# A change to a kernel

A Trainium2 kernel in Tile. Each change is traced through the code before it is run; then its result is given, and at the end why.

## The inputs

From the reference program:

~~~python
D_MODEL = 1024
BATCH = 1
SEQ = 512
DEPTH = 1
DEC_BATCH = 1
DEC_SEQ = 2048
PAST_LEN = 128
HEAD_DIM = 64
DIFF_HEADS = D_MODEL // (4 * HEAD_DIM)
DIFF_VDIM = 2 * HEAD_DIM
DIFF_WIDTH = DIFF_HEADS * DIFF_VDIM
SWA_HEADS = D_MODEL // (2 * HEAD_DIM)
SWA_KV_HEADS = SWA_HEADS // 4
SWA_GROUP = SWA_HEADS // SWA_KV_HEADS
SWA_WIDTH = SWA_HEADS * HEAD_DIM
MIX_WIDTH = DIFF_WIDTH + SWA_WIDTH
WINDOW = 128
BLOCK = 128
QBLOCK = 128
N_EXPERTS = 16
EXPERT_FF = 1024
CAPACITY_FACTOR = 2
ROPE_THETA = 10000.0
EPS = 1e-6
W_DQ = DIFF_HEADS * 2 * HEAD_DIM
W_DK = DIFF_HEADS * 2 * HEAD_DIM
W_DV = DIFF_WIDTH
W_SQ = SWA_HEADS * HEAD_DIM
W_SK = SWA_KV_HEADS * HEAD_DIM
W_SV = SWA_KV_HEADS * HEAD_DIM
IN_WIDTH = W_DQ + W_DK + W_DV + W_SQ + W_SK + W_SV
kernel_name = "hymba_diff_band_gqa_expert_choice_encoder"
_drawn_inputs = setup_inputs
def setup_inputs(seed: int = 0) -> dict:
    key = jax.random.key(seed)
    ks = jax.random.split(key, 24)
    f32 = jnp.float32
    nrm = lambda k, shape, s: jax.random.normal(k, shape, f32) * s
    gain = lambda k, shape: 1.0 + 0.05 * jax.random.normal(k, shape, f32)
    return {
        "x_prompt": nrm(ks[0], (BATCH, SEQ, D_MODEL), 1.0),
        "x_sample": nrm(ks[1], (DEC_BATCH, DEC_SEQ, D_MODEL), 1.0),
        "attn_norm": gain(ks[2], (DEPTH, D_MODEL)),
        "w_in": nrm(ks[3], (DEPTH, D_MODEL, IN_WIDTH), D_MODEL ** -0.5),
        "diff_q_norm": gain(ks[4], (DEPTH, HEAD_DIM)),
        "diff_k_norm": gain(ks[5], (DEPTH, HEAD_DIM)),
        "lambda_q1": nrm(ks[6], (DEPTH, HEAD_DIM), 0.1),
        "lambda_k1": nrm(ks[7], (DEPTH, HEAD_DIM), 0.1),
        "lambda_q2": nrm(ks[8], (DEPTH, HEAD_DIM), 0.1),
        "lambda_k2": nrm(ks[9], (DEPTH, HEAD_DIM), 0.1),
        "diff_subln": gain(ks[10], (DEPTH, DIFF_VDIM)),
        "swa_q_norm": gain(ks[11], (DEPTH, HEAD_DIM)),
        "swa_k_norm": gain(ks[12], (DEPTH, HEAD_DIM)),
        "swa_sink": nrm(ks[13], (DEPTH, SWA_HEADS), 0.5),
        "w_out": nrm(ks[14], (DEPTH, MIX_WIDTH, D_MODEL), MIX_WIDTH ** -0.5),
        "ffn_norm": gain(ks[15], (DEPTH, D_MODEL)),
        "w_router": nrm(ks[16], (DEPTH, D_MODEL, N_EXPERTS), D_MODEL ** -0.5),
        "w_gate": nrm(ks[17], (DEPTH, N_EXPERTS, D_MODEL, EXPERT_FF), D_MODEL ** -0.5),
        "w_up": nrm(ks[18], (DEPTH, N_EXPERTS, D_MODEL, EXPERT_FF), D_MODEL ** -0.5),
        "w_down": nrm(ks[19], (DEPTH, N_EXPERTS, EXPERT_FF, D_MODEL), EXPERT_FF ** -0.5),
    }
def setup_inputs(seed=0):
    import zlib
    import numpy as np
    out = dict(_drawn_inputs(seed))
    spreads = {}
    factors = {'lambda_q1': 87.24,
     'lambda_k2': 100.924,
     'swa_q_norm': 6.672,
     'swa_k_norm': 8.0,
     'swa_sink': 8.0,
     'lambda_k1': 3.313}
    for name, (base, spread) in spreads.items():
        noise = np.random.default_rng([zlib.crc32(name.encode()), seed]).standard_normal(out[name].shape)
        drawn = base * np.exp(spread * noise) if base else spread * noise
        out[name] = __import__('jax').numpy.asarray(drawn.astype(out[name].dtype))
    for name, factor in factors.items():
        out[name] = (out[name] * factor).astype(out[name].dtype)
    return out
~~~

## The kernel

This version passes the check below. Parts that the changes do not touch are left out, as marked.

~~~python
import math
from contextlib import ExitStack
import concourse.bass as bass
import concourse.tile as tile
from concourse import mybir
from concourse.masks import make_identity
F32 = mybir.dt.float32
F32R = mybir.dt.float32r
BF = mybir.dt.bfloat16
I32 = mybir.dt.int32
AF = mybir.ActivationFunctionType
OP = mybir.AluOpType
AX = mybir.AxisListType.X
PSUM = bass.MemoryType.PSUM
DRAM = bass.MemoryType.DRAM
P = 128
D = 1024
KD = D // P
HD = 64
NS, NP = 16, 4
NB = NS + NP
T = NB * P
HEADS = 4
E = 16
CS, CP = 256, 64
NTOK = CS + CP
FF = 1024
# ... lines 28 to 31 left out
class Plan:
# ... lines 33 to 37 left out
        for name, n, key in s.listed(ring):
# ... lines 39 to 45 left out
        for name, n, key in s.listed(ring):
# ... lines 47 to 60 left out
    def run(s):
        n = len(s.ops)
        after = [[] for _ in range(n)]
# ... lines 64 to 68 left out
        for i in range(n):
            if not left[i]:
                wait.setdefault(s.ops[i][0], []).append(i)
        order = []
        for _ in range(n):
# ... lines 74 to 84 left out
            for j in after[i]:
# ... lines 86 to 88 left out
                if not left[j]:
                    wait.setdefault(s.ops[j][0], []).append(j)
        for t, i in sorted(order):
            s.ops[i][2](*s.ops[i][3])
def hybrid_encoder_kernel(tc, a, out_s, out_p):
    nc = tc.nc
    ctx = ExitStack()
    def pool(stack, name, bufs=1, space=None, side=None):
        if space is DRAM:
            return stack.enter_context(tc.tile_pool(name=name, bufs=bufs, space=space))
        kw = {} if space is None else {"space": space}
        if side is not None:
            kw["side"] = side
        return stack.enter_context(tc.tile_pool(name=name, bufs=bufs, reuse_waits="tile", **kw))
    with ctx:
# ... lines 104 to 112 left out
        n2s_d = dram.tile([NS * P, D], F32, name="n2s_d")
        n2p_d = dram.tile([NP * P, D], F32, name="n2p_d")
# ... lines 115 to 117 left out
        ident = cst.tile([P, P], F32, name="ident")
        ones = cst.tile([P, P], BF, name="ones")
        tri = cst.tile([P, P], BF, name="tri")
# ... lines 121 to 124 left out
        iota_s = cst.tile([P, CS], BF, name="iota_s")
        iota_p = cst.tile([P, 2 * CP], BF, name="iota_p")
# ... lines 127 to 133 left out
        def split_w(hi, lo, raw, gain=None):
            if gain is None:
                nc.scalar.activation(hi, raw, AF.Copy)
                nc.vector.tensor_sub(lo, raw, hi.bitcast(F32))
            else:
                nc.scalar.activation(hi, raw, AF.Copy, scale=gain)
                nc.vector.scalar_tensor_tensor(lo, raw, gain, hi.bitcast(F32), op0=OP.mult, op1=OP.subtract)
        def mm3(out, xh, xl, wh, wl, start, stop):
            nc.tensor.matmul(out, xh, wh, start=start, stop=False)
            nc.tensor.matmul(out, xh, wl, start=False, stop=False)
            nc.tensor.matmul(out, xl, wh, start=False, stop=stop)
        def posblk(b):
            return b if b < NS else b - NS
        with ExitStack() as st:
# ... lines 148 to 164 left out
                return [(p or xsp).tile([P, KD, P], F32R, name=f"x{c}", bufs=1 if p else 2) for c in "hl"]
# ... lines 166 to 181 left out
                raw = wr.tile([P, 4, 512], F32, name="wraw")
# ... lines 183 to 190 left out
                    t = xtp.tile([P, NS, HD], F32, name="cs", tag="xtok")
# ... lines 192 to 244 left out
                hl = wk.tile([P, HEADS, 2, P], F32R, name="hl")
# ... lines 246 to 279 left out
            Z, R, X = {}, {}, {}
# ... lines 281 to 503 left out
                sm = SM[b, h] = smp.tile([P, 3 * P], F32, name="sm", bufs=7)
# ... lines 505 to 538 left out
                    PT[b, c] = ptp.tile([P, 2, 3, 2, P], F32R, name="pt")
# ... lines 540 to 590 left out
            def at(dt, f, *args):
                events.append((clock[0] + dt, len(events), f, args))
            def tick(dt):
                clock[0] += dt
                while True:
                    due = [e for e in events if e[2] is not None and e[0] <= clock[0]]
                    if not due:
                        return
                    e = min(due, key=lambda e: e[:2])
                    events[e[1]] = (e[0], e[1], None, None)
                    e[2](*e[3])
# ... lines 602 to 619 left out
            def band_ops(b, h):
                c, g, odd = h // 2, h // 4, h % 2
                s, m, t, pt, po, o = (b, h, "s"), (b, h, "m"), (b, h, "t"), (b, c, "pt"), (b, g, "po"), (b, g, "o")
# ... lines 623 to 677 left out
        wrw = pool(ctx, "wrE", 2, side="right")
# ... lines 679 to 682 left out
        with ExitStack() as st:
# ... lines 684 to 718 left out
            class Unit:
# ... lines 720 to 732 left out
                def q(u, j):
                    c, half = divmod(j, 2)
# ... lines 735 to 744 left out
                def exp(u, j):
                    c, half = divmod(j, 2)
                    if j == 0:
                        u.pr = {}
                        u.sm = wk.tile([P, 2, 2], F32, name="csum")
                    if half == 0:
                        u.pr[c] = pp.tile([P, NS * P], F32, name=f"p{c}", bufs=3 - c)
                    nc.scalar.activation(u.pr[c][:, half * 1024:(half + 1) * 1024], u.S.pop(j), AF.Exp,
                                         bias=u.mx[:, c, 2:], scale=SCALE, accum_out=u.sm[:, c, half:half + 1])
                def sums(u):
                    u.r = wk.tile([P, 2], F32, name="cr")
                    nc.vector.tensor_add(u.r, u.sm[:, :, 0], u.sm[:, :, 1])
                    u.ratio()
# ... lines 758 to 770 left out
                def t(u, g):
                    u.pt = ps1.tile([P, 4, P], F32, name="cpt")
# ... lines 773 to 828 left out
            class Prompt(Unit):
# ... lines 830 to 842 left out
                def exp(u):
                    u.pr = [pp.tile([P, NP * P], F32, name=f"p{c}") for c in range(2)]
# ... lines 845 to 861 left out
            def load_wo(c, h):
                raw = wo_raw[c, h] = wrw.tile([P, 2048], F32, name="wraw")
# ... lines 864 to 886 left out
                return [mxp.tile([P, KD, P], F32R, name=f"mt{c}") for c in "hl"]
# ... lines 888 to 895 left out
            def first_split(i):
                src = first["t"] if i < 2 else MX[0][1]
                hi, lo = (t[:, i // 2 * 4:i // 2 * 4 + 4] for t in MT[0])
# ... lines 899 to 908 left out
            H, N2, NT_, MT, MX, RT, first = ({} for _ in range(7))
# ... lines 910 to 916 left out
            def plan_values(h):
                pl.op(-1, "load", 5, load_values, h, w=[("v", h)], ring=("vd", 2, ("v", h)))
            stream = [(h, i) for h in range(HEADS) for i in range(NS // 4)]
            plan_queries(*stream.pop(0))
            plan_keys(0)
            plan_values(0)
            plan_queries(*stream.pop(0))
            plan_keys(1)
            late = NS * (HEADS - 1)
            for h in range(HEADS):
                for i in range(NS):
                    if h * NS + i == late + NS - 3:
                        pl.op(-1, "load", 2, first_mx, w=["mx"], r=[("st", late + j) for j in range(4)])
                        pl.op(late + NS - 4, "pe", 0.44, first_t, r=["mx"], w=["mt"], ring=("t", 1, "mt"))
                        for j, (e, d) in enumerate((("act", 0.5), ("dve", 0.6), ("act", 0.6), ("pool", 1.25))):
                            pl.op(late + NS - 4, e, d, first_split, j, r=["mx", "mt"] + [("ms", j - 1)] * (j % 2), w=[("ms", j)])
                    Unit(h * NS + i, h, i).plan(pl)
                    if i % 4 == 3 and stream:
                        plan_queries(*stream.pop(0))
# ... lines 936 to 939 left out
            for c in range(2):
                for h in range(2):
                    raw = ("wr", c, h)
                    pl.op(-1, "load", 3, load_wo, c, h, w=[raw], ring=("wr", 2, raw))
                    for k in range(0 if c else 4):
                        hi, n = ("wh", h, k), late + 4 + 4 * h + k
                        pl.op(n, "act", 0.6, split_wo_h, c, h, k, r=[raw, ("wh", 0, 0)], w=[hi], ring=None if h + k else ("kd0", 1, hi))
                        pl.op(n, "pool", 1.25, split_wo_l, c, h, k, nc.gpsimd, r=[raw, hi], w=[("wl", h, k)])
            for k in range(KD):
                pl.op(late + NS + 8, "pe", 0.64, first_out, k, r=[("wl", 1, 3), ("ms", 3 if k > 3 else 1)], w=["out"],
                      ring=None if k else ("s", 3, "out"))
            pl.op(late + NS + 8, "dve", 0.6, first_add, r=["out", "mx"])
            pl.run()
        affs = keep.tile([P, NS, E], F32, name="affs")
        affp = keep.tile([P, NP, E], F32, name="affp")
        slots = keep.tile([P, NS, E], F32, name="slots")
        slotp = keep.tile([P, NP, E], F32, name="slotp")
        auxs = keep.tile([P, NS, E, 5], BF, name="auxs")
        auxp = keep.tile([P, NP, E, 5], BF, name="auxp")
        tk = pool(ctx, "topk", side="right")
        bits = 3
        nj = (1 << bits) - 1
        steps = tk.tile([P, 30 // bits, nj], I32, name="steps")
        def choose(aff, slot, nb, C, nm):
# ... lines 964 to 971 stand in the diff
            base = wk.tile([P, nj, E], I32, name="base" + nm, bufs=1)
            nc.vector.memset(th, 0)
            cf = cand.bitcast(F32)
            def over(x):
                return x[:, None, :].to_broadcast([P, nj, E])
            for i in range(30 // bits):
                bit = 30 - bits * (i + 1)
                step = steps[:, i, :, None].to_broadcast([P, nj, E])
                if i == 0:
                    nc.vector.tensor_tensor(cand, over(th), step, op=OP.bitwise_or)
                else:
                    nc.vector.tensor_tensor(cand, over(r), base, op=OP.bitwise_or)
                nc.vector.tensor_tensor(cmp, aff[:, None].to_broadcast([P, nj, nb, E]),
                                        cf[:, :, None, :].to_broadcast([P, nj, nb, E]), op=OP.is_ge)
                if i:
                    nc.vector.tensor_tensor(th, th, r, op=OP.bitwise_or)
                if bit:
# ... lines 989 to 995 stand in the diff
                with nc.allow_low_precision(reason="sums of at most seven equal powers of two are exact"):
                    nc.vector.tensor_reduce(r, t.rearrange("p j e -> p e j"), axis=AX, op=OP.add)
            nc.vector.tensor_tensor(th, th, r, op=OP.bitwise_or)
            thb = th.bitcast(F32)[:, None, :].to_broadcast([P, nb, E])
# ... lines 1000 to 1063 stand in the diff
            wp = pool(st, "wD")
            wk = pool(st, "wkD", 2)
# ... lines 1066 to 1074 stand in the diff
                for k in range(4):
                    nc.tensor.transpose(pt[:, k, :], mx[0][:, k * P:(k + 1) * P], ident)
                split_w(hi[:, :4], lo[:, :4], pt)
                nc.scalar.activation(hi[:, 4:], mx[1], AF.Copy)
                nc.gpsimd.tensor_sub(lo[:, 4:], mx[1], hi[:, 4:].bitcast(F32))
                return hi, lo
            def slow(b):
                return NS <= b < NB - 1
            def split_n(b):
                src = N2[b]
                pt = ps.tile([P, KD, P], F32, name="dpt")
                for k in range(KD):
                    nc.tensor.transpose(pt[:, k, :], src[:, k * P:(k + 1) * P], ident)
                hi = wk.tile([P, KD, P], F32R, name="nth", bufs=1)
                lo = wk.tile([P, KD, P], F32R, name="ntl", bufs=1)
                split_w(hi, lo, pt)
                NT_[b] = hi, lo
            def where(b):
                return (out_s, n2s_d, b, affs) if b < NS else (out_p, n2p_d, b - NS, affp)
            def outproj(b, c):
                mh, ml = MT[b]
                cs = slice(c * 512, (c + 1) * 512)
                o = ps.tile([P, 512], F32, name="do", bufs=2)
                for k in range(KD):
                    mm3(o, mh[:, k, :], ml[:, k, :], wo[c][:, 0, k], wo[c][:, 1, k], k == 0, k == KD - 1)
                    tick(1)
                h = H[b]
                nc.vector.tensor_add(h[:, cs], o, h[:, cs])
            def norm2(b):
                out, n2d, r, aff = where(b)
# ... lines 1105 to 1111 stand in the diff
                if slow(b):
                    nc.scalar.activation(n2, h, AF.Copy, scale=s[:, 2:3])
# ... lines 1114 to 1139 stand in the diff
                nc.vector.tensor_scalar(sm[:, 1:2], sm[:, 0:1], -1.0, None, op0=OP.mult)
                nc.scalar.activation(lg, lg, AF.Exp, bias=sm[:, 1:2], accum_out=sm[:, 2:3])
                nc.vector.reciprocal(sm[:, 3:4], sm[:, 2:3])
                nc.vector.tensor_scalar(aff[:, r, :], lg, sm[:, 3:4], None, op0=OP.mult)
            bcast_row(ffn_g, a["ffn_norm"], D)
            nc.sync.dma_start(wrr, a["w_router"].rearrange("(k p) e -> p k e", p=P))
            for h in range(2):
                for k in range(4):
# ... lines 1148 to 1153 stand in the diff
                    try:
                        next(gens[0])
                    except StopIteration:
                        gens.pop(0)
            for h in range(2):
                load_prompt(h)
# ... lines 1160 to 1166 stand in the diff
                    load_res(b + 1)
                if b == 0:
                    for j in range(HEADS * NP):
                        at(14 + 18 * j, lambda j=j: Prompt(0, j // NP, j % NP).start())
                    for h in range(2, HEADS):
                        at(72 * h - 50, load_prompt, h)
                if b == NS + 1:
                    rest.close()
                    wsp = pool(ctx, "wsE", 3, side="right")
# ... lines 1176 to 1194 stand in the diff
                tick(1)
# ... lines 1196 to 1264 stand in the diff
            def first_turn(x, q):
                if q < 4:
                    pt = ps.tile([P, 2, 2 * P], F32, name="pt0", tag=f"gu{q % 2}")
                    ks, ts = slice(2 * q, 2 * q + 2), slice(0, 2 * P)
                else:
                    pt = ps.tile([P, KD, CP], F32, name="pt0", tag="dn")
                    ks, ts = slice(0, KD), slice(2 * P, NT)
                for i, k in enumerate(range(ks.start, ks.stop)):
                    for gi, (t0, n) in enumerate(groups):
# ... lines 1274 to 1281 stand in the diff
                pt = ps.tile([P, 512], F32, name="pt", bufs=1)
                for gi, (t0, n) in enumerate(groups):
# ... lines 1284 to 1316 stand in the diff
                        fs = slice((f % 4) * 512, (f % 4 + 1) * 512)
                        if gi < 2:
                            ts = slice(gi * P, (gi + 1) * P)
                            mm3(p, x.hh[:, f, ts], x.hl[:, f, ts], wh[:, fs], wl[:, fs], f == 0, f == KD - 1)
                        else:
# ... lines 1322 to 1386 stand in the diff
    v = {k: np.asarray(x) for k, x in inputs.items()}
    x = np.ascontiguousarray(np.concatenate([v["x_sample"][0], v["x_prompt"][0]], axis=0))
    w_in = v["w_in"][0]
    a = {"x": x}
    a["xT"] = x.reshape(NB, P, KD, P).transpose(0, 3, 2, 1)
    a["w_in"] = w_in[:, :2048].reshape(KD, P, 4, 512).transpose(2, 1, 0, 3)
    a["w_in_kv"] = w_in[:, 2048:].reshape(KD, P, 256).transpose(1, 0, 2)
    for n in ("attn_norm", "diff_q_norm", "diff_k_norm", "lambda_q1", "lambda_k1", "lambda_q2", "lambda_k2",
              "diff_subln", "swa_q_norm", "swa_k_norm", "swa_sink", "w_out", "ffn_norm", "w_router"):
        a[n] = v[n][0]
    a["attn_norm"] = a["attn_norm"].reshape(KD, P).T
    gu = np.stack([v["w_gate"][0], v["w_up"][0]], axis=0)
    a["w_gu"] = gu.reshape(2, E, KD, P, FF // P, P).transpose(1, 4, 3, 0, 2, 5).reshape(E, FF // P, P, 2048)
    a["w_dn"] = v["w_down"][0].reshape(E, 2, 4, P, 2, 512).transpose(0, 4, 1, 3, 2, 5).reshape(E, 2, 2, P, 2048)
    inv = (np.float32(1.0) / (10000.0 ** (np.arange(0, HD, 2) / HD)).astype(np.float32)).astype(np.float32)
    ang = np.arange(NS * P, dtype=np.float32)[:, None] * inv[None, :]
    ang = np.concatenate([ang, ang], axis=-1).astype(np.float64)
    sgn = np.where(np.arange(HD) < HD // 2, -1.0, 1.0)
    cs = np.stack([np.cos(ang), np.sin(ang) * sgn]).astype(np.float32)
    a["cos_sin"] = cs.reshape(2, NS, P, HD).transpose(2, 0, 1, 3)
    return {k: np.ascontiguousarray(x) for k, x in a.items()}
def kernel(**inputs):
    import numpy as np
    import concourse.bacc as bacc
    from concourse.bass_utils import run_bass_kernel_spmd
# ... lines 1412 to 1415 left out
    outs = [nc.dram_tensor(f"out_{i}_dram", s, mybir.dt.from_np(np.dtype(d)), kind="ExternalOutput").ap()
            for i, (s, d) in enumerate(_OUTS)]
# ... lines 1418 to 1422 left out
~~~

## The check

Each version is built for the chip and then run in the instruction-level simulator with its race detector on. The run must end, and the outputs must be finite and agree with the reference within bounds. A version can fail by a data race, a semaphore race, a deadlock, NaN or inf, wrong values, a read of memory that it has not written, or a refusal by the build. The simulator fills memory that was never written with NaN and refuses most reads of bytes that still belong to an earlier tile. Tile gives a tile its slot at its first write; tiles of one tag take their slots in the order in which the code first writes them, while other ready work may be reordered; a deadlock over slots is found when the kernel is built.

## Change 1, to the kernel above

~~~diff
--- before.py
+++ after.py
@@ -964,8 +964,7 @@
             wk = tk
             th = wk.tile([P, E], I32, name="th" + nm, bufs=1)
             cand = wk.tile([P, nj, E], I32, name="cand" + nm, bufs=1)
-            size = max(2 * nj, 16) * nb * E // 4
-            cmp = wk.tile([P, size], F32, name="cmp" + nm, tag="cmp" + nm, bufs=1).bitcast(BF)
+            cmp = wk.tile([P, 8 * nb * E], BF, name="cmp" + nm, bufs=1)
             cmp = cmp[:, :nj * nb * E].rearrange("p (j b e) -> p j b e", j=nj, b=nb)
             t = wk.tile([P, nj, E], F32, name="t" + nm, bufs=1)
             r = wk.tile([P, E], I32, name="r" + nm, bufs=1)
@@ -989,7 +988,7 @@
                     nc.vector.tensor_tensor(base, over(th), steps[:, i + 1, :, None].to_broadcast([P, nj, E]),
                                             op=OP.bitwise_or)
                 yield
-                cv = small_ps()[:, :nj * E].rearrange("p (j e) -> p j e", e=E)
+                cv = cnt_ps()[:, :nj * E].rearrange("p (j e) -> p j e", e=E)
                 for b in range(nb):
                     nc.tensor.matmul(cv, ones, cmp[:, :, b, :], start=(b == 0), stop=(b == nb - 1))
                 nc.vector.tensor_scalar(t, cv, float(C), float(1 << bit), op0=OP.is_ge, op1=OP.mult)
@@ -1000,64 +999,121 @@
             m = wk.tile([P, 2, nb, E], BF, name="gteq" + nm, bufs=1)
             nc.vector.tensor_tensor(m[:, 0], aff, thb, op=OP.is_gt)
             nc.vector.tensor_tensor(m[:, 1], aff, thb, op=OP.is_equal)
+            cnt = wk.tile([P, E], BF, name="cnt" + nm, bufs=1)
+            with nc.allow_low_precision(reason="sums of at most sixteen ones are exact"):
+                nc.vector.tensor_reduce(cnt, m[:, 0].rearrange("p b e -> p e b"), axis=AX, op=OP.add)
             yield
-            n = 2 * nb * E
-            run = wk.tile([P, size], F32, name="run" + nm, tag="cmp" + nm, bufs=1)
-            run = [run[:, i * n:(i + 1) * n].rearrange("p (s b e) -> p s b e", s=2, b=nb) for i in range(2)]
-            def sums(lhs):
-                x = small_ps()[:, :n].rearrange("p (s b e) -> p s b e", s=2, e=E)
-                nc.tensor.matmul(x, lhs, m, start=True, stop=True)
-                return x
-            eng = nc.gpsimd if nb == NS else nc.vector
-            nc.scalar.activation(run[0], sums(ones), AF.Copy)
-            st, cur = 1, 0
-            while st < nb:
-                x, y = run[cur], run[1 - cur]
-                eng.tensor_tensor(y[:, :, st:], x[:, :, st:], x[:, :, :nb - st], op=OP.add)
-                eng.tensor_copy(y[:, :, :st], x[:, :, :st])
-                st, cur = 2 * st, 1 - cur
-            if nb == NS:
-                for _ in range(3):
-                    yield
-            incl, s0 = run[cur], run[1 - cur]
-            pre = sums(tri)
-            nc.vector.tensor_tensor(s0[:, :, 1:], pre[:, :, 1:], incl[:, :, :nb - 1], op=OP.add)
-            nc.vector.tensor_copy(s0[:, :, 0], pre[:, :, 0])
-            nc.vector.tensor_tensor(s0[:, 1], s0[:, 1], incl[:, 0, nb - 1, None, :].to_broadcast([P, nb, E]), op=OP.add)
+            s0 = cnt_ps()[:, :2 * nb * E].rearrange("p (s b e) -> p s b e", s=2, e=E)
+            nc.tensor.matmul(s0, tri, m, start=True, stop=False)
+            for d in range(1, nb):
+                nc.tensor.matmul(s0[:, :, d:], ones, m[:, :, :nb - d], start=False, stop=False)
+            nc.tensor.matmul(s0[:, 1], ones, cnt[:, None, :].to_broadcast([P, nb, E]), start=False, stop=True)
+            sel = wk.tile([P, 2, nb, E], F32, name="sel" + nm, bufs=1)
+            for s in range(2):
+                nc.vector.scalar_tensor_tensor(sel[:, s], s0[:, s], -4096.0, m[:, s], op0=OP.add, op1=OP.mult)
+            nc.vector.scalar_tensor_tensor(slot, sel[:, 0], 4096.0, sel[:, 1], op0=OP.add, op1=OP.add)
             yield
-            for s in range(2):
-                nc.vector.scalar_tensor_tensor(s0[:, s], s0[:, s], -4096.0, m[:, s], op0=OP.add, op1=OP.mult)
-            nc.vector.scalar_tensor_tensor(slot, s0[:, 0], 4096.0, s0[:, 1], op0=OP.add, op1=OP.add)
-            yield
-        def gate_parts(aff, aux, nb, nm):
+        def places(aux, nb):
             nc.gpsimd.tensor_copy(aux[:, :, :, 0], pid_i[:, :nb, None].to_broadcast([P, nb, E]))
             nc.gpsimd.tensor_copy(aux[:, :, :, 1], bid_i[:, :nb, None].to_broadcast([P, nb, E]))
+        def gate_parts(aff, aux, nb, nm):
             r = tk.tile([P, nb, E], F32, name="gres" + nm, bufs=1)
             nc.gpsimd.tensor_copy(aux[:, :, :, 2], aff)
+            yield
             nc.gpsimd.tensor_sub(r, aff, aux[:, :, :, 2])
+            yield
             nc.gpsimd.tensor_copy(aux[:, :, :, 3], r)
+            yield
             nc.gpsimd.tensor_sub(r, r, aux[:, :, :, 3])
+            yield
             nc.gpsimd.tensor_copy(aux[:, :, :, 4], r)
+            yield
+        FC = FF // P
         chunks = []
         for e in range(E):
-            chunks += [a["w_gu"][e, f] for f in range(FF // P)]
-            chunks += [a["w_dn"][e, half, q] for half in range(2) for q in range(2)]
-        state = {"load": 0, "split": 0, "raw": {}, "w": {}}
+            one = [((e, f), a["w_gu"][e, f]) for f in range(FC)]
+            one += [((e, FC + q), a["w_dn"][e, q // 2, q % 2]) for q in range(4)]
+            if e == 1:
+                both = zip(one[:FC], chunks[:FC])
+                one = [*(c for pair in both for c in pair), *one[FC:FC + 2], *chunks[FC:FC + 2], *one[FC + 2:], *chunks[FC + 2:]]
+            chunks += one
+        raws, split, loaded = [], {}, [0]
         def w_load():
-            i = state["load"]
-            if i < len(chunks):
+            if loaded[0] < len(chunks):
+                key, src = chunks[loaded[0]]
                 raw = wrw.tile([P, 2048], F32, name="wraw")
-                nc.sync.dma_start(raw, chunks[i])
-                state["raw"][i] = raw
-                state["load"] += 1
-        def w_split():
-            i = state["split"]
-            if i < len(chunks):
-                hi = wsp.tile([P, 2048], F32R, name="whi")
-                lo = wsp.tile([P, 2048], F32R, name="wlo")
-                split_w(hi, lo, state["raw"].pop(i))
-                state["w"][i] = (hi, lo)
-                state["split"] += 1
+                nc.sync.dma_start(raw, src)
+                raws.append((key, raw))
+                loaded[0] += 1
+        def w_split(part=None):
+            if raws:
+                key, raw = raws[0]
+                if not part:
+                    split[key] = [wsp.tile([P, 2048], F32R, name=f"w{c}") for c in ("hi", "lo")]
+                hi, lo = split[key]
+                if part is None:
+                    split_w(hi, lo, raw)
+                else:
+                    cs = slice(part * 512, (part + 1) * 512)
+                    nc.scalar.activation(hi[:, cs], raw[:, cs], AF.Copy)
+                    nc.gpsimd.tensor_sub(lo[:, cs], raw[:, cs], hi[:, cs].bitcast(F32))
+                if part is None or part == 3:
+                    raws.pop(0)
+        NT = NTOK
+        groups = [(0, P), (P, P), (2 * P, CP)]
+        class Exp:
+            pass
+        def onehot_s(x, b0=0, b1=NS):
+            if b0 == 0:
+                oh = wrw.tile([P, 2048], F32, name="wraw").bitcast(BF) if x.e == 0 else wkE.tile([P, NS * CS], BF, name="oh", bufs=1)
+                x.oh = oh.rearrange("p (b c) -> p b c", b=NS)
+            for b in range(b0, b1):
+                nc.vector.tensor_scalar(x.oh[:, b, :], iota_s, slots[:, b, x.e:x.e + 1], None, op0=OP.is_equal)
+        def onehot_p(x):
+            x.ohp = wkE.tile([P, NP, 2 * CP], BF, name="ohp", bufs=1)
+            for b in range(NP):
+                nc.vector.tensor_scalar(x.ohp[:, b, :], iota_p, slotp[:, b, x.e:x.e + 1], None, op0=OP.is_equal)
+        def pick(x, g0, g1):
+            e = x.e
+            if g0 == 0:
+                x.idx = tk.tile([P, 3], I32, name="idx", bufs=3)
+                x.gate = tk.tile([P, 3], F32, name="gate", bufs=3)
+                x.xes = {}
+            pa = cnt_ps()
+            pav = pa[:, :24].rearrange("p (g c) -> p g c", g=3)
+            for gi in range(g0, g1):
+                nb = NS if gi < 2 else NP
+                for b in range(nb):
+                    lhs = x.oh[:, b, gi * P:(gi + 1) * P] if gi < 2 else x.ohp[:, b, :]
+                    rhs = (auxs if gi < 2 else auxp)[:, b, e, :]
+                    nc.tensor.matmul(pav[:, gi, :5], lhs, rhs, start=(b == 0), stop=(b == nb - 1))
+            gs = slice(g0, g1)
+            ax = tk.tile([P, 3, 5], F32, name="ax", bufs=2)
+            nc.vector.tensor_copy(ax[:, gs], pav[:, gs, :5])
+            nc.vector.scalar_tensor_tensor(x.idx[:, gs], ax[:, gs, 1], float(P), ax[:, gs, 0], op0=OP.mult, op1=OP.add)
+            nc.vector.tensor_reduce(x.gate[:, gs], ax[:, gs, 2:5], axis=AX, op=OP.add)
+            if x.e == 0 and g0 == 0:
+                xs = wrw.tile([P, 2048], F32, name="wraw")
+            for gi in range(g0, g1):
+                n = groups[gi][1]
+                if x.e == 0 and gi < 2:
+                    xe = x.xes[gi] = xs[:, gi * D:(gi + 1) * D]
+                else:
+                    xe = x.xes[gi] = wkE.tile([P, D], F32, name=f"xe{gi}", bufs=1)
+                nc.gpsimd.indirect_dma_start(
+                    out=xe[:n, :], out_offset=None, in_=(n2s_d if gi < 2 else n2p_d)[:, :],
+                    in_offset=bass.IndirectOffsetOnAxis(ap=x.idx[:n, gi:gi + 1], axis=0))
+        X = []
+        for e in range(E):
+            x = Exp()
+            x.e = e
+            X.append(x)
+        def first_sample(x):
+            yield from choose(affs, slots, NS, CS, "s")
+            for b in range(0, NS, 8):
+                onehot_s(x, b, b + 8)
+                yield
+            pick(x, 0, 2)
         rest = ExitStack()
         pp = pool(rest, "hD", 2, side="right")
         with ExitStack() as st:
@@ -1066,9 +1122,11 @@
             ps = pss = ps1 = pool(st, "psD", 1, PSUM)
             def small_ps():
                 return ps.tile([P, 512], F32, name="cpo")
+            def cnt_ps():
+                return ps.tile([P, 2, 512], F32, name="s")[:, 0]
             ffn_g = wp.tile([P, D], F32, name="ffn_g")
             wrr = wp.tile([P, KD, E], F32, name="wrr")
-            wrh = wp.tile([P, KD, 2, E], F32R, name="wrh")
+            wrh = tk.tile([P, KD, 2, E], F32R, name="wrh")
             def split_m(mx):
                 hi, lo = mt_tiles()
                 pt = ps.tile([P, 4, P], F32, name="cpt")
@@ -1105,7 +1163,7 @@
                 h = H[b]
                 nc.sync.dma_start(out[r * P:(r + 1) * P, :], h)
                 s = wk.tile([P, 3], F32, name="dst")
-                n2 = wk.tile([P, D], F32, name="n2", bufs=1)
+                n2 = tk.tile([P, D], F32, name="n2")
                 nc.scalar.activation(n2, h, AF.Square, accum_out=s[:, 0:1])
                 nc.vector.tensor_scalar(s[:, 1:2], s[:, 0:1], 1.0 / D, EPS, op0=OP.mult, op1=OP.add)
                 pow_mhalf(s[:, 2:3], s[:, 1:2], 1)
@@ -1114,26 +1172,24 @@
                     nc.gpsimd.tensor_mul(n2, n2, ffn_g)
                 else:
                     nc.vector.scalar_tensor_tensor(n2, h, s[:, 2:3], ffn_g, op0=OP.mult, op1=OP.mult)
-                if b == NB - 1:
-                    slot()
                 nc.sync.dma_start(n2d[r * P:(r + 1) * P, :], n2)
                 N2[b] = n2
-            def router(b):
+            def router(b, pr=None):
                 nh, nl = NT_[b]
-                pr = small_ps()
+                pr = small_ps() if pr is None else pr
                 for j, n in enumerate((nh, nl)):
                     for k in range(KD):
                         nc.tensor.matmul(pr[:2 * E, :P], wrh[:, k].rearrange("p s e -> p (s e)"), n[:, k, :],
                                          start=(j == 0 and k == 0), stop=(j == 1 and k == KD - 1))
-                lt = wk.tile([2 * E, P], F32, name="lt", bufs=1)
+                lt = tk.tile([2 * E, P], F32, name="lt")
                 nc.scalar.activation(lt, pr[:2 * E, :P], AF.Copy)
                 RT[b] = pr, lt
             def router_2(b):
                 out, n2d, r, aff = where(b)
                 pr, lt = RT.pop(b)
                 nc.tensor.transpose(pr[:, P:P + 2 * E], lt, ident[:2 * E, :2 * E])
-                lg = wk.tile([P, E], F32, name="lg")
-                sm = wk.tile([P, 4], F32, name="dsm")
+                lg = tk.tile([P, E], F32, name="lg", bufs=2)
+                sm = tk.tile([P, 4], F32, name="dsm", bufs=2)
                 nc.vector.tensor_copy(lg, pr[:, P + E:P + 2 * E])
                 nc.vector.tensor_add(lg, lg, pr[:, P:P + E])
                 nc.vector.tensor_reduce(sm[:, 0:1], lg, axis=AX, op=OP.max)
@@ -1148,6 +1204,7 @@
                     split_wo_h(1, h, k)
                     split_wo_l(1, h, k, nc.vector)
             split_w(wrh[:, :, 0, :], wrh[:, :, 1, :], wrr)
+            SLOTS = (3, 8, 12, 17), (3, 8, 12, 17), (2, 6, 10, 12, 14, 17)
             gens = []
             def slot():
                 if gens:
@@ -1160,7 +1217,7 @@
             for i in range(30 // bits):
                 for j in range(nj):
                     at(40 + i, nc.gpsimd.memset, steps[:, i, j:j + 1], (j + 1) << (30 - bits * (i + 1)))
-            for b in range(NB + 1):
+            for b in range(NB):
                 if b + 2 < NB:
                     MX[b + 2] = load_mx(b + 2)
                 if b + 1 < NB:
@@ -1176,19 +1233,27 @@
                 if b >= 1:
                     if slow(b - 1):
                         at(12, split_n, b - 1)
-                    if b < NB:
-                        t = 15 if slow(b - 1) else 13
-                        at(t, router, b - 1)
-                        at(t + 2, router_2, b - 1)
+                    t = 15 if slow(b - 1) else 13
+                    at(t, router, b - 1)
+                    at(t + 2, router_2, b - 1)
                     if b == NS:
-                        at(16, lambda: gens.append(choose(affs, slots, NS, CS, "s")))
-                at(3, slot)
-                at(10, slot)
-                if b < NB - 1:
-                    at(17, slot)
+                        gens.append(first_sample(X[0]))
+                        parts = gate_parts(affs, auxs, NS, "s")
+                        at(17, slot)
+                if b > NS:
+                    for t in SLOTS[b - NS - 1]:
+                        at(t, slot)
+                    at(9, next, parts, None)
+                    at(14, next, parts, None)
+                if b == 2:
+                    at(3, places, auxs, NS)
+                    at(9, places, auxp, NP)
+                if NS < b < NB - 1:
+                    for i in range(4):
+                        at(1 + 4 * i, w_split, i)
                 if b == 0:
                     tick(8)
-                elif b < NB:
+                else:
                     outproj(b, 0)
                 if b >= 1 and not slow(b - 1):
                     split_n(b - 1)
@@ -1196,69 +1261,21 @@
                 if b + 1 < NB:
                     MT[b + 1] = split_m(MX[b + 1])
                 tick(1)
-                if b < NB:
-                    outproj(b, 1)
-                    norm2(b)
-                else:
-                    tick(8)
-                    router(b - 1)
-                    router_2(b - 1)
-                if b == NB - 3:
+                outproj(b, 1)
+                norm2(b)
+                if b == 1:
                     w_load()
                     w_load()
-                if b == NB - 1:
-                    w_split()
-                    w_split()
-                    w_load()
-                    w_load()
-            gate_parts(affs, auxs, NS, "s")
-            gate_parts(affp, auxp, NP, "p")
+            while gens:
+                slot()
         stay.close()
         pst = pool(ctx, "psT", 1, PSUM)
-        def small_ps():
+        def cnt_ps():
             return pst.tile([P, 512], F32, name="cnt")
         with ExitStack() as st:
-            wk = pool(st, "wkE", 2)
+            wk = wkE = pool(st, "wkE", 2)
             xp = pool(st, "xE", 2)
             ps = pool(st, "psE", 2, PSUM)
-            NT = NTOK
-            groups = [(0, P), (P, P), (2 * P, CP)]
-            class Exp:
-                pass
-            def onehot_s(x, b0=0, b1=NS):
-                if b0 == 0:
-                    x.oh = wk.tile([P, NS, CS], BF, name="oh", bufs=1)
-                for b in range(b0, b1):
-                    nc.vector.tensor_scalar(x.oh[:, b, :], iota_s, slots[:, b, x.e:x.e + 1], None, op0=OP.is_equal)
-            def onehot_p(x):
-                x.ohp = wk.tile([P, NP, 2 * CP], BF, name="ohp", bufs=1)
-                for b in range(NP):
-                    nc.vector.tensor_scalar(x.ohp[:, b, :], iota_p, slotp[:, b, x.e:x.e + 1], None, op0=OP.is_equal)
-            def pick(x, g0, g1):
-                e = x.e
-                if g0 == 0:
-                    x.idx = wk.tile([P, 3], I32, name="idx")
-                    x.gate = wk.tile([P, 3], F32, name="gate")
-                    x.xes = {}
-                pa = small_ps()
-                pav = pa[:, :24].rearrange("p (g c) -> p g c", g=3)
-                for gi in range(g0, g1):
-                    nb = NS if gi < 2 else NP
-                    for b in range(nb):
-                        lhs = x.oh[:, b, gi * P:(gi + 1) * P] if gi < 2 else x.ohp[:, b, :]
-                        rhs = (auxs if gi < 2 else auxp)[:, b, e, :]
-                        nc.tensor.matmul(pav[:, gi, :5], lhs, rhs, start=(b == 0), stop=(b == nb - 1))
-                gs = slice(g0, g1)
-                ax = wk.tile([P, 3, 5], F32, name="ax")
-                nc.vector.tensor_copy(ax[:, gs], pav[:, gs, :5])
-                nc.vector.scalar_tensor_tensor(x.idx[:, gs], ax[:, gs, 1], float(P), ax[:, gs, 0], op0=OP.mult, op1=OP.add)
-                nc.vector.tensor_reduce(x.gate[:, gs], ax[:, gs, 2:5], axis=AX, op=OP.add)
-                for gi in range(g0, g1):
-                    n = groups[gi][1]
-                    xe = x.xes[gi] = wk.tile([P, D], F32, name=f"xe{gi}", bufs=1)
-                    nc.gpsimd.indirect_dma_start(
-                        out=xe[:n, :], out_offset=None, in_=(n2s_d if gi < 2 else n2p_d)[:, :],
-                        in_offset=bass.IndirectOffsetOnAxis(ap=x.idx[:n, gi:gi + 1], axis=0))
             def new_x(x):
                 x.xh = xp.tile([P, KD, NT], F32R, name="xeh")
                 x.xl = xp.tile([P, KD, NT], F32R, name="xel")
@@ -1274,8 +1291,12 @@
                         if ts.start <= t0 < ts.stop:
                             t0 -= ts.start
                             nc.tensor.transpose(pt[:, i, t0:t0 + n], x.xes[gi][:n, k * P:(k + 1) * P], ident[:n, :n])
-                nc.scalar.activation(x.xh[:, ks, ts], pt, AF.Copy)
-                nc.vector.tensor_sub(x.xl[:, ks, ts], pt, x.xh[:, ks, ts].bitcast(F32))
+                if q == 4:
+                    x.xp = xp.tile([P, KD, 2 * CP], F32R, name="xp", bufs=1)
+                    x.hp = xp.tile([P, KD, 2 * CP], F32R, name="hp", bufs=1)
+                    split_w(x.xp[:, :, :CP], x.xp[:, :, CP:], pt)
+                else:
+                    split_w(x.xh[:, ks, ts], x.xl[:, ks, ts], pt)
             def turn(x, k):
                 if k == 0:
                     new_x(x)
@@ -1284,33 +1305,62 @@
                     nc.tensor.transpose(pt[:, t0:t0 + n], x.xes[gi][:n, k * P:(k + 1) * P], ident[:n, :n])
                 nc.scalar.activation(x.xh[:, k, :], pt[:, :NT], AF.Copy)
                 nc.vector.tensor_sub(x.xl[:, k, :], pt[:, :NT], x.xh[:, k, :].bitcast(F32))
-            def gate_up(x, f, mid):
-                wh, wl = state["w"].pop(x.e * 12 + f)
+            def gate_up(x, f, n, mid, step):
+                wh, wl = split.pop((x.e, f))
                 wh = wh.rearrange("p (s k f) -> p s k f", s=2, f=P)
                 wl = wl.rearrange("p (s k f) -> p s k f", s=2, f=P)
                 pg = []
                 for s in range(2):
                     p = ps.tile([P, 512], F32, name=f"gu{s}")
                     for k in range(KD):
-                        nc.tensor.matmul(p[:, :NT], wh[:, s, k, :], x.xh[:, k, :], start=(k == 0), stop=False)
-                        nc.tensor.matmul(p[:, :NT], wh[:, s, k, :], x.xl[:, k, :], start=False, stop=False)
-                        nc.tensor.matmul(p[:, :NT], wl[:, s, k, :], x.xh[:, k, :], start=False, stop=(k == KD - 1))
+                        mm3(p[:, :n], wh[:, s, k, :], wl[:, s, k, :], x.xh[:, k, :n], x.xl[:, k, :n], k == 0, k == KD - 1)
+                        step()
                     pg.append(p)
                     if s == 0:
-                        w_split()
-                        w_load()
                         mid()
                 hr = wk.tile([P, NT], F32, name="hr")
-                nc.scalar.activation(hr, pg[0][:, :NT], AF.Silu)
-                nc.vector.tensor_mul(hr, hr, pg[1][:, :NT])
-                nc.scalar.activation(x.hh[:, f, :NT], hr, AF.Copy)
+                nc.scalar.activation(hr[:, :n], pg[0][:, :n], AF.Silu)
+                nc.vector.tensor_mul(hr[:, :n], hr[:, :n], pg[1][:, :n])
+                nc.scalar.activation(x.hh[:, f, :n], hr[:, :n], AF.Copy)
                 nc.vector.tensor_sub(x.hl[:, f, :], hr[:, :2 * P], x.hh[:, f, :2 * P].bitcast(F32))
-                nc.vector.tensor_sub(x.hh[:, f, NT:], hr[:, 2 * P:], x.hh[:, f, 2 * P:NT].bitcast(F32))
-            def down(x, half):
-                ws = [state["w"].pop(x.e * 12 + 8 + 2 * half + q) for q in range(2)]
+                if n == NT:
+                    nc.vector.tensor_sub(x.hh[:, f, NT:], hr[:, 2 * P:], x.hh[:, f, 2 * P:NT].bitcast(F32))
+            def gate_up_p(x, f):
+                wh, wl = (w.rearrange("p (s k f) -> p k s f", s=2, f=P) for w in split.pop((x.e, f)))
+                p = ps.tile([P, 512], F32, name="dn")[:, :2 * P]
+                for k in range(KD):
+                    nc.tensor.matmul(p, x.xp[:, k], wh[:, k], start=(k == 0), stop=False)
+                    nc.tensor.matmul(p, x.xp[:, k], wl[:, k], start=False, stop=(k == KD - 1))
+                g = x.g = wk.tile([P, 2 * P], F32, name="gup", bufs=1)[:CP]
+                nc.scalar.activation(g, p[CP:], AF.Copy)
+                nc.vector.tensor_add(g, g, p[:CP])
+            def gate_up_p2(x, f):
+                pt = ps.tile([P, 512], F32, name="pt0", tag="dn")
+                for s in range(2):
+                    nc.tensor.transpose(pt[:, s * CP:(s + 1) * CP], x.g[:, s * P:(s + 1) * P], ident[:CP, :CP])
+                hr = wk.tile([P, NT], F32, name="hr")[:, :CP]
+                nc.scalar.activation(hr, pt[:, :CP], AF.Silu)
+                nc.vector.tensor_mul(hr, hr, pt[:, CP:2 * CP])
+                nc.scalar.activation(x.hp[:, f, :CP], hr, AF.Copy)
+                nc.vector.tensor_sub(x.hp[:, f, CP:], hr, x.hp[:, f, :CP].bitcast(F32))
+            def down_p(x, half):
                 if half == 0:
-                    x.ys = [wk.tile([P, D], F32, name=f"y{gi}", bufs=1) for gi in range(3)]
-                for gi in range(3):
+                    x.yp = tk.tile([P, D], F32, name="n2")
+                p = ps.tile([P, 512], F32, name="dn")
+                for q in range(2):
+                    wh, wl = split.pop((x.e, FC + 2 * half + q))
+                    for f in range(4):
+                        fs = slice(f * 512, (f + 1) * 512)
+                        for i, w in enumerate((wh, wl)):
+                            nc.tensor.matmul(p, x.hp[:, 4 * q + f], w[:, fs], start=(q == f == i == 0), stop=(q == 1 and f == 3 and i == 1))
+                    w_split()
+                    w_load()
+                nc.vector.tensor_scalar(x.yp[:, half * 512:(half + 1) * 512], p, x.gate[:, 2:3], None, op0=OP.mult)
+            def down(x, half, ngr=3, step=lambda: None):
+                ws = [split.pop((x.e, FC + 2 * half + q)) for q in range(2)]
+                if half == 0:
+                    x.ys = [wk.tile([P, D], F32, name=f"y{gi}", bufs=1) for gi in range(ngr)]
+                for gi in range(ngr):
                     p = ps.tile([P, 512], F32, name="dn")
                     for f in range(KD):
                         wh, wl = ws[f // 4]
@@ -1322,65 +1372,111 @@
                             hs = x.hh[:, f, 2 * P:]
                             nc.tensor.matmul(p, hs, wh[:, fs], start=(f == 0), stop=False)
                             nc.tensor.matmul(p, hs, wl[:, fs], start=False, stop=(f == KD - 1))
-                    if gi != 1:
+                        step()
+                    if gi != 1 or ngr == 2:
                         w_split()
                         w_load()
                     nc.vector.tensor_scalar(x.ys[gi][:, half * 512:(half + 1) * 512], p, x.gate[:, gi:gi + 1], None, op0=OP.mult)
-            def scatter(x):
-                for gi in range(3):
-                    idx = x.idx[:, gi:gi + 1]
-                    if gi < 2:
-                        nc.gpsimd.indirect_dma_start(
-                            out=out_s, out_offset=bass.IndirectOffsetOnAxis(ap=idx, axis=0),
-                            in_=x.ys[gi], in_offset=None, compute_op=OP.add)
-                    else:
-                        for hf in range(2):
-                            nc.gpsimd.indirect_dma_start(
-                                out=out_p, out_offset=bass.IndirectOffsetOnAxis(ap=idx[:CP], axis=0),
-                                in_=x.ys[gi][hf * CP:(hf + 1) * CP, :], in_offset=None, compute_op=OP.add)
-            X = []
-            for e in range(E):
-                x = Exp()
-                x.e = e
-                X.append(x)
-            def first_sample(x):
-                yield from gens[0]
-                for b in range(0, NS, 8):
-                    onehot_s(x, b, b + 8)
+            def scatter(idx, y, out):
+                nc.gpsimd.indirect_dma_start(out=out, out_offset=bass.IndirectOffsetOnAxis(ap=idx, axis=0),
+                                             in_=y, in_offset=None, compute_op=OP.add)
+            def scatter_s(x):
+                for gi in range(2):
+                    scatter(x.idx[:, gi:gi + 1], x.ys[gi], out_s)
+            def scatter_p(x, y):
+                for hf in range(2):
+                    scatter(x.idx[:CP, 2:3], y[hf * CP:(hf + 1) * CP, :], out_p)
+            def last_block(x, y):
+                b = NB - 1
+                hi, lo = (xp.tile([P, KD, NT], F32R, name=n)[:, :, :P] for n in ("xeh", "xel"))
+                for g in range(2):
+                    pt = ps.tile([P, 4, P], F32, name="pt0", tag="dn")
+                    for k in range(4):
+                        nc.tensor.transpose(pt[:, k, :], N2[b][:, (4 * g + k) * P:(4 * g + k + 1) * P], ident)
+                    split_w(hi[:, 4 * g:4 * g + 4], lo[:, 4 * g:4 * g + 4], pt)
+                NT_[b] = hi, lo
+                yield
+                router(b, ps.tile([P, 512], F32, name="pt", bufs=1))
+                yield
+                router_2(b)
+                for _ in gate_parts(affp, auxp, NP, "p"):
+                    pass
+                yield from choose(affp, slotp, NP, CP, "p")
+                onehot_p(x)
+                onehot_s(y)
+                yield
+                pick(x, 2, 3)
+                onehot_p(y)
+                yield
+                pick(y, 0, 3)
+                for _ in range(4):
                     yield
-                pick(x, 0, 2)
-                new_x(x)
-            fs = first_sample(X[0])
-            for _ in choose(affp, slotp, NP, CP, "p"):
-                next(fs, None)
-            for _ in fs:
+                first_turn(x, 4)
+                yield
+                for k in range(KD):
+                    turn(y, k)
+                    yield
+            def new_h(x):
+                x.hh = xp.tile([P, KD, NT + CP], F32R, name="hh", bufs=1)
+                x.hl = xp.tile([P, KD, 2 * P], F32R, name="hl", bufs=1)
+            x, y = X[:2]
+            lb = last_block(x, y)
+            next(lb)
+            new_x(x)
+            for q in range(4):
+                first_turn(x, q)
+            w_load()
+            w_load()
+            new_h(x)
+            for f in range(FC):
+                for t in (4, 12):
+                    at(t, next, lb, None)
+                for i in range(4):
+                    at(2 + 4 * i, w_split, i)
+                at(15, w_load)
+                gate_up(x, f, 2 * P, lambda: None, lambda: tick(1))
+            for half in range(2):
+                for t in range(2, 33, 5):
+                    at(t, next, lb, None)
+                down(x, half, 2, lambda: tick(2))
+            for _ in lb:
                 pass
-            onehot_p(X[0])
-            pick(X[0], 2, 3)
-            for q in range(5):
-                first_turn(X[0], q)
-            for e in range(E):
+            scatter_s(x)
+            for e in range(1, E):
                 x = X[e]
                 y = X[e + 1] if e + 1 < E else None
-                x.hh = xp.tile([P, KD, NT + CP], F32R, name="hh", bufs=1)
-                x.hl = xp.tile([P, KD, 2 * P], F32R, name="hl", bufs=1)
-                for f in range(FF // P):
+                new_h(x)
+                for f in range(FC):
                     def mid():
-                        if y is None:
-                            return
-                        if f == 0:
+                        if y is not None and f >= 4:
+                            turn(y, 2 * (f - 4))
+                        w_split()
+                        w_load()
+                        if y is not None and f == 0:
                             onehot_s(y)
                             onehot_p(y)
-                        if f == 2:
+                        if y is not None and f == 2:
                             pick(y, 0, 3)
-                        if f >= 4:
-                            turn(y, 2 * (f - 4))
-                    gate_up(x, f, mid)
+                    gate_up(x, f, NT, mid, lambda: None)
+                    if e == 1:
+                        if f:
+                            gate_up_p2(X[0], f - 1)
+                        gate_up_p(X[0], f)
                     if y is not None and f >= 4:
                         turn(y, 2 * (f - 4) + 1)
+                    if e == 1:
+                        w_split()
+                        w_load()
                 for half in range(2):
                     down(x, half)
-                scatter(x)
+                    if e == 1:
+                        if half == 0:
+                            gate_up_p2(X[0], FC - 1)
+                        down_p(X[0], half)
+                scatter_s(x)
+                scatter_p(x, x.ys[2])
+                if e == 1:
+                    scatter_p(X[0], X[0].yp)
 _OUTS = [((NP * P, D), "float32"), ((NS * P, D), "float32")]
 def _layout(inputs):
     import numpy as np
~~~

### Trace

1. Hunks in order.
 - `choose`: `cmp` becomes a BF tile, counts move to `cnt_ps`, and the log-step scan becomes shifted matmuls into one PSUM tile with new `cnt` and `sel`.
 - `gate_parts` splits into `places` plus a generator.
 - `chunks` get keys, and expert 0 is listed a second time, woven with expert 1. `w_split` gains parts.
 - `onehot_*`, `pick` and `first_sample` move earlier. For expert 0 they take `wraw` slots.
 - D phase: `cnt_ps` on tag `s`; `n2`, `wrh`, `lt`, `lg`, `dsm` move to `tk`; new `SLOTS`; the extra trip `b == NB` is dropped.
 - E phase: expert 0's samples run first, `last_block` is woven in, and expert 0's prompt part runs beside expert 1.

2. Are the slot numbers right? `s0` is 2·16·16 = 512 fp32, one bank. `tri` with `start=True` covers all of it, so the later `start=False` matmuls add. For d = 1..15, `s0[:, :, d:]` receives `ones` times `m[:, :, :nb - d]`, so block b gets the totals of blocks 0..b-1. The last matmul adds the total of greater entries to half 1 through `cnt` (at most 16, exact in BF). That equals the old result. The matmul with `stop=True` writes only half 1, while half 0 is read too. The Trainium skill (PSUM) says `last_mm` acts as 0x0 and that a synchronised partial read is allowed. Each `scalar_tensor_tensor` in the loop over `s` has one PSUM tensor input and writes `sel`. The formula for `slot` is unchanged. Closed.

3. Does `first_sample` finish in D? `choose` yields 10 times in the loop, then after `m` and after `slot`: 12. Two one-hot yields make 14, and call 15 runs `pick` and ends. The calls are 1 at b=16, then 4, 4 and 6: 15. A block has 8+1+1+8 = 18 ticks, so events at 17 fire. At b=16, `router_2(15)` at 15 precedes the first slot at 17, so `affs` is complete. `gate_parts` has five steps; the fifth is at b=19, t=9, and `pick` is at t=17. `places` filled columns 0 and 1 at b=2. Closed.

4. PSUM in D: `cnt_ps` takes tag `s` in shape [P,2,512]. Printed tags are `cpo` 1, `cpt` 1, `dpt` 2, `do` 2 and `s` 2, eight banks. The Prompt's use of `s` stands in omitted lines. Each count is written and read inside one `slot` call, so no count is held over a yield. In E: `gu0`, `gu1`, `dn` at 2 each, `pt` 1, `cnt` 1, eight again.

5. `wraw`, two slots. The two loads at b=1 are chunks 0 and 1, after the `wo` splits. Parts 0..3 of chunk 0 run at b=17 and of chunk 1 at b=18; `wsp` is made at b=17 before them. `oh` is first written at b=19 (call 13) into chunk 0's old slot: 2048 F32 as 4096 BF equals 16·256. `xs` takes the other. Both are read out by `pick` and `first_turn(x, 0..3)` before the two E-phase loads. Closed.

6. `whi`/`wlo`, three slots. In expert 0, f uses chunk f and splits f+2, whose slot held f-1, already consumed. At f=7 chunk 9 is split. `down` half 0 uses 8 and 9; it splits 10, then 11 into 8's slot after both groups. Half 1 ends with 12 and 13 split, which are (1,0) and (0,0). Expert 1, f=0: uses 12, splits 14, uses 13, splits 15 over 12. At f=7 it uses 26 and 27 and splits 28 and 29, keys (1,8) and (1,9). `down` splits 30, then 31 over 28. `down_p` uses 30, splits 32 over 29, uses 31, splits 33 over 30. The second half does the same with 32..37. Expert 2 starts with 36 and 37 ready. Every popped key exists.

7. `last_block`: one call at the start, 16 in the gate loop, 14 in the downs (2, 7, ..., 32 in 32 ticks). Its yields are 3 up to the first inside `choose`, 14 after `choose`, 15 and 16, 17..20, 21 after `first_turn(x, 4)`, 29 after the turns. 31 calls suffice, and a drain loop follows. It reads `N2[19]` and `wrh` from `tk`, which outlives D. Its `xeh` is slot 0, X[0]'s is slot 1, and X[1] takes slot 0 after the router.

8. Does `xe2` deadlock? `pick(x, 2, 3)` writes X[0]'s `xe2`, and `pick(y, 0, 3)` then asks for the same single slot before `first_turn(x, 4)` reads the former. The second write must wait for that read. Does the read need anything behind the second write? It needs X[0]'s gather, `ident` and a `dn` bank. One of the two `dn` slots is held by the open `down` group, which needs only weights, `hh` and `hl`; the other turns over. Nothing there depends on X[1]'s gather, and other ready work may pass the waiting gather. No cycle.

9. Expert 0's prompt path. `x.xp` is [hi 64 | lo 64] as stationary; `p` rows 0-63 are the hi products and 64-127 the lo products. `activation(g, p[CP:])` moves partition 64 to 0, both quadrant starts, and `tensor_add` has one PSUM input. The rhs is [P,2,128] into a [P,256] output: 256 columns each, 2-D against 3-D, whose acceptance the printed lines do not show. Two transposes fill gate and up; a second start clears bits, not data. `gup` has one slot, and `gate_up_p2(f-1)` precedes `gate_up_p(f)`. `down_p` puts hi and lo rows in `yp`, gated on all 128 rows since `iota_p` has 2·CP columns, and both halves are scattered with add. Numbers agree.

10. Uninitialised reads? With n=256 expert 0 reads only `xh[:, :, :256]` and `hh` columns below 256. `down` has `ngr=2`, so gate column 2 is not used there. `idx` and `gate` have 3 slots: X[0], X[1], X[2]; X[3]'s `pick` is in e=2, after X[0]'s scatter. Closed.

11. Space in E, bytes: `wkE` 37376, `xE` 69632, `wsE` 49152, `wrE` 16384, `tk` about 19500, `keep` 5952, sum near 198000, plus small constants, against about 208 KiB. Room remains. D's total cannot be formed; most of its `tk` growth is moved from other D pools.

12. No fault follows from a printed line. The riskiest access is X[1]'s `xe2` write, closed by `first_turn(x, 4)` needing nothing behind it. Residual doubts are the mixed-rank matmul and the unseen D space. The forecast is a pass.

Verdict before the run: it passes the check (chance of passing: 75 in 100).

### Result

The version deadlocked.

~~~text
DeadlockException: Deadlock detected!
Tile xe2_18774 (needed by I-18777, InstDMACopy from kernel.py::1103) is waiting for a slot of tag 'xe2' (without tag= or offset=, a tile's tag is its name) of pool 'wkE' (bufs=1); all of that tag's slots are held by xe2_18685.
Tile wraw_18830 (needed by I-18831, InstDMACopy from kernel.py::1045) is waiting for a slot of tag 'wraw' (without tag= or offset=, a tile's tag is its name) of pool 'wrE' (bufs=2); all of that tag's slots are held by wraw_18550, wraw_18789.
If the tiles on a line above must be live at the same time, raise bufs= for their tag or give some of them another tag.
  line 1514, in kernel: with tile.TileContext(nc) as tc:
~~~

## Trying a fix

`xe2_18774` is X[1]'s tile in `pick(y, 0, 3)`; `xe2_18685` is X[0]'s, read only by the later `first_turn(x, 4)`. By call count the gather I-18777 is issued at f=7, t=12. Part 3 of chunk 9, at t=14, puts `nc.gpsimd.tensor_sub` behind it on Pool. `wraw_18550` is likely chunk 9's raw tile, so kept; `wraw_18789` would be chunk 11's, `wraw_18830` chunk 12's. `down` half 0 needs chunk 9's `lo`, so its group 0 stays open, and the transposes of `first_turn(x, 4)` are written behind it on TensorE. Step 8 missed this edge through Pool. The change's order in `last_block` sets it off. X[0]'s read must precede X[1]'s gather; swapping them costs no space, unlike `bufs=2`. Elsewhere the printed turns already precede the next `pick`.

~~~diff
--- before.py
+++ after.py
@@ -1409,9 +1409,9 @@
                 onehot_p(y)
                 yield
+                first_turn(x, 4)
+                yield
                 pick(y, 0, 3)
                 for _ in range(4):
                     yield
-                first_turn(x, 4)
-                yield
                 for k in range(KD):
                     turn(y, k)
~~~

`first_turn(x, 4)` now falls at f=7, t=12, before any `down` group takes a `dn` bank, and needs only X[0]'s earlier gather. X[1]'s gather then waits for work already ahead of it, so Pool moves on to the remaining splits. The yield count is unchanged and the turns of X[1] keep their calls; no byte is added. The remaining risk is a second fault hidden by the deadlock, in slots, races or the prompt path's values. Chance of passing: 84 in 100.

The patched version passed the check.

The run confirms the order: with `first_turn(x, 4)` ahead of `pick(y, 0, 3)` the deadlock is gone, with no second fault. It does not test the chunk numbers; the patched version was not run on a chip. The patch cures the fault. It gives up calls between X[0]'s gather and its reader. The forecast's "needs only X[0]'s earlier gather" is false: the read also needs `ident` and a `dn` bank. Its "so Pool moves on to the remaining splits" is false as well: the patch moves `pick(y, 0, 3)` to the 18th call, at tick 2 of `down` half 0, after the last Pool quarter of chunk 9 at f=7, t=14, and the later splits call `split_w` on the other engines. So the patch both issues the read first and takes that quarter from behind the gather, and the run does not separate the two.

## Why change 1 failed

The deciding rule joins the slot and the queue: a tile's slot passes on only after its last read, and under `tc.manual_schedule()`, which this kernel enters, an engine issues its instructions in the order written, so everything behind a write that waits for a slot waits too. With one slot of `xe2`, X[1]'s gather therefore waits for X[0]'s last read wherever that read stands, and the read must not need work queued behind the gather. In the kernel before the change, `first_turn` read X[0]'s `xe2` before the next expert's `pick`.

On a chip. The build stops while the instructions are being ordered, so no program exists and nothing reaches a chip.

The trace in hindsight. Step 8 went wrong. It found the right pair and asked the right question, then closed it with "Nothing there depends on X[1]'s gather, and other ready work may pass the waiting gather". Under the kernel's `tc.manual_schedule()` no later Pool work may pass the waiting gather, and the Pool work that follows the gather in the code was not listed.

"The other turns over" is also false. By the 21st call, at tick 18, the code has written group 0 and begun group 1 on TensorE, so `first_turn(x, 4)`, written behind them, waits for group 0 itself. Its "only weights" include the `wlo` quarter that Pool still owes.

Step 6 noted that chunk 9 is split at f=7 but not on which engine. Step 7's call count was right and already placed the reader four calls after the writer. Step 12 repeats step 8's error when it calls the `xe2` write closed by `first_turn(x, 4)` "needing nothing behind it". Its mixed-rank matmul and D-space doubts are no faults: the patched version keeps both.

To carry over. When a change interleaves two experts through a one-slot tag under `tc.manual_schedule()`, check that the last read of the old tile is issued before the new tile's first write; if not, list what that waiting write's engine issues next and whether the read needs the write or any of that work, directly, through another tag's slots or through the written order of its own engine.
